# Layer-entry scheduling of the mixer: interleaving the first q projection with the value projection, pulling the next projection ahead of the pending row statistics, and a deeper split-weight ring

A Trainium2 kernel in Tile, reviewed for correctness before it was run.

## The reference

~~~python
import jax, jax.numpy as jnp
from jax import lax
import numpy as np
D_MODEL = 1024
BATCH = 1
SEQ = 512
DEPTH = 2
D_MIX = D_MODEL
ATTN_WIDTH = D_MIX // 2
ATTN_HEAD_DIM = 64
ATTN_HEADS = ATTN_WIDTH // ATTN_HEAD_DIM
DILATED_PATTERNS = ((128, 1), (512, 4), (2048, 16))
ROPE_THETA = 10000.0
MLSTM_WIDTH = D_MIX - ATTN_WIDTH
MLSTM_HEADS = 4
MLSTM_HEAD_DIM = MLSTM_WIDTH // MLSTM_HEADS
MLSTM_CHUNK = 128
MLSTM_CONV = 5
PROJ_COLS = 3 * ATTN_WIDTH + 4 * MLSTM_WIDTH + 4 * MLSTM_HEADS
D_FF = ((8 * D_MODEL // 3 + 255) // 256) * 256
FFN_CONV = 3
NORM_EPS = 1e-6
NEG_INF = -1e30
kernel_name = 'hybrid_dilated_attn_mlstm_convffn'
def rms_norm(x, g):
    xf = x.astype(jnp.float32)
    y = xf * lax.rsqrt(jnp.mean(xf * xf, axis=-1, keepdims=True) + NORM_EPS)
    return (y * g.astype(jnp.float32)).astype(x.dtype)
def depthwise_conv_centred(x, w, b):
    k = w.shape[0]
    pad = k // 2
    s = x.shape[1]
    xp = jnp.pad(x, ((0, 0), (pad, pad), (0, 0)))
    out = xp[:, 0:s] * w[0]
    for j in range(1, k):
        out = out + xp[:, j:j + s] * w[j]
    return out + b
def apply_rotary(t):
    s, dh = t.shape[2], t.shape[3]
    inv_freq = ROPE_THETA ** (-jnp.arange(0, dh, 2, dtype=jnp.float32) / dh)
    ang = jnp.arange(s, dtype=jnp.float32)[:, None] * inv_freq[None, :]
    cos, sin = jnp.cos(ang), jnp.sin(ang)
    t1, t2 = t[..., :dh // 2], t[..., dh // 2:]
    return jnp.concatenate([t1 * cos - t2 * sin, t2 * cos + t1 * sin], axis=-1)
def dilated_window_branch(q, k, v, window, dilation):
    b, h, s, dh = q.shape
    half = window // (2 * dilation)
    blk = half
    n_sub = s // dilation
    nb = -(-n_sub // blk)
    lp = nb * blk
    def to_sub(t):
        return jnp.swapaxes(t.reshape(b, h, n_sub, dilation, dh), 2, 3)
    qs = jnp.pad(to_sub(q), ((0, 0), (0, 0), (0, 0), (0, lp - n_sub), (0, 0)))
    kpad = ((0, 0), (0, 0), (0, 0), (blk, lp - n_sub + blk), (0, 0))
    ks = jnp.pad(to_sub(k), kpad)
    vs = jnp.pad(to_sub(v), kpad)
    def band(t):
        return jnp.concatenate(
            [t[:, :, :, i * blk:i * blk + lp].reshape(b, h, dilation, nb, blk, dh) for i in range(3)], axis=4)
    qb = qs.reshape(b, h, dilation, nb, blk, dh)
    kb, vb = band(ks), band(vs)
    scores = jnp.einsum('bhrnqe,bhrnke->bhrnqk', qb, kb) * (dh ** -0.5)
    qi = jnp.arange(nb)[:, None] * blk + jnp.arange(blk)[None, :]
    ki = jnp.arange(nb)[:, None] * blk - blk + jnp.arange(3 * blk)[None, :]
    off = ki[:, None, :] - qi[:, :, None]
    valid = (jnp.abs(off) <= half) & (ki[:, None, :] >= 0) & (ki[:, None, :] < n_sub)
    scores = jnp.where(valid, scores, NEG_INF)
    m = jnp.max(scores, axis=-1, keepdims=True)
    p = jnp.exp(scores - m)
    den = jnp.sum(p, axis=-1)
    out = jnp.einsum('bhrnqk,bhrnke->bhrnqe', p, vb) / den[..., None]
    lse = m[..., 0] + jnp.log(den)
    out = jnp.swapaxes(out.reshape(b, h, dilation, lp, dh)[:, :, :, :n_sub], 2, 3).reshape(b, h, s, dh)
    lse = jnp.swapaxes(lse.reshape(b, h, dilation, lp)[:, :, :, :n_sub], 2, 3).reshape(b, h, s)
    return out, lse
def dilated_attention(q, k, v):
    outs, lses = [], []
    for window, dilation in DILATED_PATTERNS:
        o, l = dilated_window_branch(q, k, v, window, dilation)
        outs.append(o)
        lses.append(l)
    wts = jax.nn.softmax(jnp.stack(lses, axis=0), axis=0)
    out = wts[0][..., None] * outs[0]
    for i in range(1, len(outs)):
        out = out + wts[i][..., None] * outs[i]
    return out
def mlstm_direction(q, k, v, log_i, log_f):
    b, h, s, dh = q.shape
    ch = MLSTM_CHUNK
    nc = s // ch
    k = k * (dh ** -0.5)
    def chunks(t):
        return jnp.moveaxis(t.reshape(b, h, nc, ch, *t.shape[3:]), 2, 0)
    causal = jnp.tril(jnp.ones((ch, ch), dtype=bool))
    def step(carry, xs):
        c_st, n_st, m_st = carry
        qc, kc, vc, lic, lfc = xs
        bcum = jnp.cumsum(lfc, axis=-1)
        dlog = bcum[..., :, None] - bcum[..., None, :] + lic[..., None, :]
        dlog = jnp.where(causal, dlog, NEG_INF)
        inter = bcum + m_st[..., None]
        m_t = jnp.maximum(inter, jnp.max(dlog, axis=-1))
        sc = jnp.einsum('bhte,bhse->bhts', qc, kc) * jnp.exp(dlog - m_t[..., None])
        g = jnp.exp(inter - m_t)
        num = jnp.einsum('bhts,bhsf->bhtf', sc, vc) + g[..., None] * jnp.einsum('bhte,bhef->bhtf', qc, c_st)
        den = jnp.sum(sc, axis=-1) + g * jnp.einsum('bhte,bhe->bht', qc, n_st)
        h_t = num / jnp.maximum(jnp.abs(den), jnp.exp(-m_t))[..., None]
        b_last = bcum[..., -1]
        wlog = b_last[..., None] - bcum + lic
        m_new = jnp.maximum(b_last + m_st, jnp.max(wlog, axis=-1))
        wexp = jnp.exp(wlog - m_new[..., None])
        decay = jnp.exp(b_last + m_st - m_new)
        c_new = decay[..., None, None] * c_st + jnp.einsum('bhs,bhse,bhsf->bhef', wexp, kc, vc)
        n_new = decay[..., None] * n_st + jnp.einsum('bhs,bhse->bhe', wexp, kc)
        return (c_new, n_new, m_new), h_t
    init = (jnp.zeros((b, h, dh, dh), jnp.float32), jnp.zeros((b, h, dh), jnp.float32),
            jnp.zeros((b, h), jnp.float32))
    _, hs = lax.scan(step, init, (chunks(q), chunks(k), chunks(v), chunks(log_i), chunks(log_f)))
    return jnp.moveaxis(hs, 0, 2).reshape(b, h, s, dh)
def hybrid_mixer(hn, w_in, mlstm_conv_w, mlstm_conv_b, mlstm_gate_b, mlstm_head_g, w_out):
    b, s, _ = hn.shape
    f32 = jnp.float32
    sizes = [ATTN_WIDTH] * 3 + [MLSTM_WIDTH] * 4 + [4 * MLSTM_HEADS]
    split_at = np.cumsum(sizes)[:-1].tolist()
    aq, ak, av, mq, mk, mv, mo, gates = jnp.split(hn @ w_in, split_at, axis=-1)
    def heads(t, n):
        return jnp.transpose(t.astype(f32).reshape(b, s, n, -1), (0, 2, 1, 3))
    q = apply_rotary(heads(aq, ATTN_HEADS))
    k = apply_rotary(heads(ak, ATTN_HEADS))
    v = heads(av, ATTN_HEADS)
    attn = dilated_attention(q, k, v)
    attn = jnp.transpose(attn, (0, 2, 1, 3)).reshape(b, s, ATTN_WIDTH).astype(hn.dtype)
    qk = jax.nn.silu(depthwise_conv_centred(jnp.concatenate([mq, mk], axis=-1), mlstm_conv_w, mlstm_conv_b))
    mq, mk = jnp.split(qk, 2, axis=-1)
    q = heads(mq, MLSTM_HEADS)
    k = heads(mk, MLSTM_HEADS)
    v = heads(mv, MLSTM_HEADS)
    g = (gates + mlstm_gate_b).astype(f32).reshape(b, s, 4, MLSTM_HEADS)
    g = jnp.transpose(g, (2, 0, 3, 1))
    h_fwd = mlstm_direction(q, k, v, g[0], jax.nn.log_sigmoid(g[1]))
    flip = lambda t: jnp.flip(t, axis=2)
    h_bwd = flip(mlstm_direction(flip(q), flip(k), flip(v), flip(g[2]), flip(jax.nn.log_sigmoid(g[3]))))
    hm = h_fwd + h_bwd
    hm = hm * lax.rsqrt(jnp.mean(hm * hm, axis=-1, keepdims=True) + NORM_EPS)
    hm = jnp.transpose(hm, (0, 2, 1, 3)).reshape(b, s, MLSTM_WIDTH)
    mlstm = (hm * mlstm_head_g.astype(f32) * jax.nn.sigmoid(mo.astype(f32))).astype(hn.dtype)
    return jnp.concatenate([attn, mlstm], axis=-1) @ w_out
def conv_ffn(hn, w_up, conv_w, conv_b, w_down):
    u = depthwise_conv_centred(hn @ w_up, conv_w, conv_b)
    gate, val = jnp.split(u, 2, axis=-1)
    return (jax.nn.gelu(gate, approximate=True) * val) @ w_down
def setup_inputs(seed: int = 0) -> dict:
    key = jax.random.key(seed)
    ks = jax.random.split(key, 16)
    def nrm(k, shape, scale):
        return jax.random.normal(k, shape, jnp.float32) * scale
    base = jnp.stack([jnp.zeros((MLSTM_HEADS,), jnp.float32),
                      jnp.linspace(3.0, 6.0, MLSTM_HEADS, dtype=jnp.float32)], axis=0)
    gate_b = (nrm(ks[5], (DEPTH, 2, 2, MLSTM_HEADS), 0.1) + base[None, None]).reshape(DEPTH, 4 * MLSTM_HEADS)
    return {
        'x': nrm(ks[0], (BATCH, SEQ, D_MODEL), 1.0),
        'mix_pre_g': 1.0 + nrm(ks[1], (DEPTH, D_MODEL), 0.02),
        'w_in': nrm(ks[2], (DEPTH, D_MODEL, PROJ_COLS), D_MODEL ** -0.5),
        'mlstm_conv_w': nrm(ks[3], (DEPTH, MLSTM_CONV, 2 * MLSTM_WIDTH), MLSTM_CONV ** -0.5),
        'mlstm_conv_b': nrm(ks[4], (DEPTH, 2 * MLSTM_WIDTH), 0.02),
        'mlstm_gate_b': gate_b,
        'mlstm_head_g': 1.0 + nrm(ks[6], (DEPTH, MLSTM_WIDTH), 0.02),
        'w_out': nrm(ks[7], (DEPTH, D_MIX, D_MODEL), D_MIX ** -0.5),
        'mix_post_g': 1.0 + nrm(ks[8], (DEPTH, D_MODEL), 0.02),
        'ffn_pre_g': 1.0 + nrm(ks[9], (DEPTH, D_MODEL), 0.02),
        'w_up': nrm(ks[10], (DEPTH, D_MODEL, 2 * D_FF), D_MODEL ** -0.5),
        'ffn_conv_w': nrm(ks[11], (DEPTH, FFN_CONV, 2 * D_FF), FFN_CONV ** -0.5),
        'ffn_conv_b': nrm(ks[12], (DEPTH, 2 * D_FF), 0.02),
        'w_down': nrm(ks[13], (DEPTH, D_FF, D_MODEL), D_FF ** -0.5),
        'ffn_post_g': 1.0 + nrm(ks[14], (DEPTH, D_MODEL), 0.02),
    }
def reference(x, mix_pre_g, w_in, mlstm_conv_w, mlstm_conv_b, mlstm_gate_b, mlstm_head_g, w_out,
              mix_post_g, ffn_pre_g, w_up, ffn_conv_w, ffn_conv_b, w_down, ffn_post_g):
    for l in range(DEPTH):
        mixed = hybrid_mixer(rms_norm(x, mix_pre_g[l]), w_in[l], mlstm_conv_w[l], mlstm_conv_b[l],
                             mlstm_gate_b[l], mlstm_head_g[l], w_out[l])
        x = x + rms_norm(mixed, mix_post_g[l])
        ff = conv_ffn(rms_norm(x, ffn_pre_g[l]), w_up[l], ffn_conv_w[l], ffn_conv_b[l], w_down[l])
        x = x + rms_norm(ff, ffn_post_g[l])
    return x
_drawn_inputs = setup_inputs
def setup_inputs(seed=0):
    import zlib
    import numpy as np
    out = dict(_drawn_inputs(seed))
    spreads = {}
    factors = {'mlstm_conv_b': 3.234, 'ffn_post_g': 3.52}
    for name, (base, spread) in spreads.items():
        noise = np.random.default_rng([zlib.crc32(name.encode()), seed]).standard_normal(out[name].shape)
        drawn = base * np.exp(spread * noise) if base else spread * noise
        out[name] = __import__('jax').numpy.asarray(drawn.astype(out[name].dtype))
    for name, factor in factors.items():
        out[name] = (out[name] * factor).astype(out[name].dtype)
    return out
~~~

## The kernel before

This version passed the check below.

Parts that the change does not touch are left out, as marked.

~~~python
from collections import deque
from contextlib import ExitStack
import concourse.bass as bass
import concourse.tile as tile
from concourse import mybir
from concourse._compat import with_exitstack
F32 = mybir.dt.float32
F32R = mybir.dt.float32r
I32 = mybir.dt.int32
AF = mybir.ActivationFunctionType
ALU = mybir.AluOpType
AX = mybir.AxisListType
PSUM = bass.MemoryType.PSUM
P = 128
T = 512
D = 1024
KT = D // P
DEPTH = 2
NT = T // P
FF = 2816
FT = FF // P
EPS = 1e-6
RAW = 3
LINE = 256
RING = 3
HD = 128
KSC = HD ** -0.5
SUM1, ROW1, SUM2, ROW2 = [int(t * 2400) for t in (0.6, 3.3, 2, 8)]
RS = -1024.0 / 27.0
C0, C1 = 5.0029696, -3.3363007
ORDER = ["Vqabk", "aqbkV", "qkVab", "qabkV"]
AR = [.55, None, None, .65]
VC = 2 * P + 16
PC = {}
# ... lines 35 to 39 left out
NPC = _o
CC = {}
# ... lines 42 to 46 left out
NCC = _o
NC0 = CC["tri_f"]
NC1 = CC["rowmask"]
class Lines:
    def __init__(self, pool, small, bufs=1):
        self.pool, self.small, self.bufs = pool, small, bufs
    def tile(self, shape, dtype, bufs=None, **kw):
        bufs = bufs or self.bufs
# ... lines 55 to 57 left out
        if n * 4 < LINE:
            return self.small.tile(shape, dtype, bufs=bufs, **kw)
        if n * 4 % LINE == 0:
            return self.pool.tile(shape, dtype, bufs=bufs, **kw)
        flat = self.pool.tile([shape[0], -(-n * 4 // LINE) * LINE // 4], dtype, bufs=bufs, **kw)[:, 0:n]
        if len(shape) == 2:
            return flat
        names = "abcd"[:len(shape) - 1]
        return flat.rearrange(f"p ({' '.join(names)}) -> p {' '.join(names)}", **dict(zip(names, shape[1:-1])))
@with_exitstack
def tile_hybrid_block(ctx: ExitStack, tc: tile.TileContext, xt, w_in, w_v, w_out, w_up, w_down, par, cst, out):
    nc = tc.nc
    pool = lambda name, **kw: ctx.enter_context(tc.tile_pool(name=name, bufs=1, **kw))
    big, small = pool("big"), pool("small")
    big.tile([P, 32], F32, name="fill")
    small.tile([P, 56], F32, name="fill_small")
    const, sm = Lines(big, small), Lines(big, small, 2)
    base = const
    wraw_p, whi_p, wlo_p = Lines(big, small, RAW), Lines(big, small, RING), Lines(big, small, RING)
    pp = pool("pp", space=PSUM)
    def mm_ps():
        return pp.tile([P, T], F32, tag="mm", bufs=3, name="mm")
    turn_ps = [0]
    def mm4_ps():
        turn_ps[0] += 1
        return o_ps() if turn_ps[0] % 4 == 3 else mm_ps()
    def s_ps():
        return pp.tile([P, T], F32, tag="s", bufs=2, name="s")
    def t_ps():
        return pp.tile([P, T], F32, tag="t", bufs=2, name="t")
    def o_ps():
        return pp.tile([P, T], F32, tag="o", bufs=1, name="o")
    f32v = lambda ap: ap.bitcast(F32)
    def lo_part(dst, src, hi):
        nc.vector.tensor_tensor(out=dst, in0=src, in1=f32v(hi), op=ALU.subtract)
    prm = [const.tile([P, NPC], F32, name=f"par{l}") for l in range(DEPTH)]
    xb = [base.tile([P, 2, T], F32, name=f"x{k}") for k in range(KT // 2)]
    x = [xb[k // 2][:, k % 2, :] for k in range(KT)]
    c0 = const.tile([P, NC0], F32, name="c0")
# ... lines 97 to 99 left out
    ones = const.tile([P, P], F32, name="ones")
    nc.gpsimd.memset(ones, 1.0)
    mean = const.tile([P, 1], F32, name="mean")
    nc.gpsimd.memset(mean, 1.0 / D)
    g05 = {}
    def gains(l):
        g05[l] = const.tile([P, 4], F32, name=f"g05_{l}")
# ... lines 107 to 109 left out
    for l in range(DEPTH):
        of = "".join(o.replace("V", "VV") for o in ORDER) + "mmmm"
        for m in range(28):
            if of[m] == "V":
                moving.add(len(plan))
            if m < 2:
                gated.add(len(plan))
                plan.append(w_v[l, m])
            else:
                plan.append(w_in[l, m])
        for m in range(8):
            plan.append(w_out[l, m])
        for m in range(44):
            plan.append(w_up[l, m])
        for m in range(8):
            plan += [w_down[l, m, :, 0:8, :], w_down[l, m, :, 8:16, :], w_down[l, m, :, 16:22, :]]
# ... lines 126 to 128 left out
    def load_raw():
# ... lines 130 to 134 left out
        raw = wraw_p.tile([P, 4 * VC], F32, tag="wraw", name="wraw")
        raw = raw[:, 0:nk * plan[i].shape[2]].rearrange("p (k m) -> p k m", k=nk)
        nc.sync.dma_start(out=raw, in_=plan[i])
        raw_q.append((raw, nk, i))
    def split_w(alloc=None):
        if not raw_q:
# ... lines 141 to 143 left out
        if i in gated:
            hi, lo = (q.tile([P, 4 * VC], F32R, tag=t, name=t).rearrange("p (k c) -> p k c", k=4)
                      for q, t in ((whi_p, "whi"), (wlo_p, "wlo")))
            nc.scalar.copy(out=hi, in_=raw)
            lo_part(lo, raw, hi)
# ... lines 149 to 152 left out
        while k < nk:
            if alloc is None:
                o = 16 if i in moving else 0
                hi, lo = (q.tile([P, 4 * VC], F32R, tag=t, name=t)[:, o:o + 8 * P].rearrange("p (k c) -> p k c", k=8)
                          for q, t in ((whi_p, "whi"), (wlo_p, "wlo")))
            else:
                hi, lo, n = alloc()
# ... lines 160 to 167 left out
        return parts
    def take():
        return ready.popleft() if ready else split_w()
    def prefetch(n):
        while len(ready) < n and raw_q:
            ready.append(split_w())
    due = []
    clock = [0, None]
    def later(rows, fn):
        due.append((clock[0] + rows, fn))
    def settle(all=False):
        due.sort(key=lambda e: e[0])
        while due and (all or due[0][0] <= clock[0]):
            with tc.issue_after(clock[1]):
                due.pop(0)[1]()
    def mac(ps, w, kk, rhs, first, last, cols=None):
        settle()
        clock[0] += 3 * (T if cols is None else cols.stop - cols.start)
        hi, lo = w[kk]
# ... lines 187 to 192 left out
    class Stream:
        def __init__(self, rate):
            self.normal = rate
            self.gens = deque()
            self.due = 0.0
        def start(self, gen, rate=None):
            self.gens.append((gen, rate or self.normal))
        def step(self):
            while self.gens:
                if next(self.gens[0][0], "end") != "end":
                    return True
                self.gens.popleft()
            return False
# ... lines 206 to 215 left out
    def rsqrt(ms, n):
        y = sm.tile([P, n], F32, tag=f"rs_y{n}", name="rs_y")
        a = sm.tile([P, n], F32, tag=f"rs_a{n}", name="rs_a")
# ... lines 219 to 225 left out
    def rsqrt_cols(ms):
        y = sm.tile([P, 2], F32, tag="rs_y2", bufs=4, name="rs_y")
        a = sm.tile([P, 2], F32, tag="rs_a2", name="rs_a")
# ... lines 229 to 240 left out
    HW_ = T // 2
    halves = [slice(0, HW_), slice(HW_, T)]
    class Stats:
        def __init__(self, own, tag):
            self.own, self.tag = own, tag
            self.acc = sm.tile([P, T], F32, tag="acc", name="acc")
            self.sp = [None, None]
            self.late = []
        def add(self, src, n, hf):
# ... lines 250 to 253 left out
            if hf is None:
                sq = sm.tile([P, T], F32, tag="sq", bufs=1, name="sq")
            else:
                tag = self.tag + ("l" if self.tag == "sqq" and n >= KT - self.own else "")
                sq = sm.tile([P, HW_], F32, tag=tag, bufs=2, name=tag)
# ... lines 259 to 278 left out
        def rstd(self, hf):
            ss = sm.tile([P, 2], F32, tag="ss", bufs=4, name="ss")
# ... lines 281 to 284 left out
    def row_of(r, ps):
        for t in range(2):
            nc.tensor.matmul(out=ps[:, t * P:(t + 1) * P], lhsT=r[:, t:t + 1].broadcast_to([P, P]), rhs=ident_rs,
                             start=True, stop=True)
        return ps
    def act_parts(k):
        hi = base.tile([P, T], F32R, tag=f"xh{k}", name="ah")
        lo = base.tile([P, T], F32R, tag=f"xl{k}", name="al")
        return hi, lo
    def pre_operand(g, k, ops, st, hf):
        parts_of(g, k, ops, hf)
        st.add(x[k][:, slice(0, T) if hf is None else halves[hf]], k, hf)
    def parts_of(g, k, ops, hf):
        cols = slice(0, T) if hf is None else halves[hf]
        hi, lo = ops[k][0][:, cols], ops[k][1][:, cols]
        xk = x[k][:, cols]
        nc.scalar.activation(out=hi, in_=xk, func=AF.Copy, scale=g)
        nc.vector.scalar_tensor_tensor(out=lo, in0=xk, scalar=g, in1=f32v(hi), op0=ALU.mult, op1=ALU.subtract)
    class PreScale:
        def __init__(self, st):
            self.st = st
            self.rt = sm.tile([P, NT], F32, tag="rt", name="rt")
            self.row = base.tile([P, T], F32, tag="prow", name="prow")
# ... lines 308 to 312 left out
        def rows(self, hf):
            if self.ps is None:
                self.ps = s_ps()
            row = row_of(self.r[hf], self.ps[:, halves[hf]])
            with tc.high_priority():
                nc.scalar.copy(out=self.row[:, halves[hf]], in_=row)
            nc.vector.tensor_scalar(self.rt[:, 2 * hf:2 * hf + 2], self.r[hf], 1.0 / RS, None, op0=ALU.mult)
        def go(self, hf, then=lambda: None):
            later(SUM2, lambda: self.sums(hf))
            later(ROW2, lambda: (self.rows(hf), then()))
    class Post:
# ... lines 324 to 330 left out
        def put(self, k, src, cols=slice(0, T)):
            c = PC[self.gname] + k
            nc.scalar.activation(out=self.mg[k][:, cols], in_=src, func=AF.Copy, scale=prm[self.l][:, c:c + 1])
        def sums(self, hf):
            self.st.flush(hf)
# ... lines 336 to 339 left out
        def finish(self, hf):
            cols = halves[hf]
            row = row_of(self.r, s_ps()[:, 0:HW_])
            if not self.final and hf == 0:
                self.st2 = Stats(1, "sqq")
            for k in range(KT):
# ... lines 346 to 352 left out
                else:
# ... lines 354 to 356 left out
                    pre_operand(prm[self.nl][:, c:c + 1], k, self.ops, self.st2, hf)
    def first_group(ws, pss, xp, scale, extra=None):
        for hf in range(2):
            cols = halves[hf]
            for k in range(KT):
                if hf == 1 and k == 0:
                    scale.go(0)
                if extra is not None:
                    extra(k, cols)
                for w, ps in zip(ws, pss):
                    mac(ps[:, cols], w, k, xp[k], k == 0, k == KT - 1, cols)
    def last_tiles(ws, kts, act, post, n0, also=None):
        for hf in range(2):
            for i, w in enumerate(ws):
                ps = mm4_ps()
                n = len(kts)
                for j, k in enumerate(kts):
                    if i == len(ws) - 1 and j == n // 2:
                        post.st.flush(hf)
                        if hf == 1 and also is not None:
                            also()
                    mac(ps[:, 0:HW_], w, k, act[k], j == 0, j == n - 1, halves[hf])
                with tc.high_priority():
                    post.st.add(ps[:, 0:HW_], n0 + i, hf)
                    post.put(n0 + i, ps[:, 0:HW_], halves[hf])
            post.go(hf)
        if post.final:
            settle(True)
    def value_macs(out, xk, w, k, cs):
        hi, lo = w
        for c in cs:
            xh, xl = (t[:, c * P:(c + 1) * P] for t in xk)
            settle()
            clock[0] += 3 * hi.shape[-1]
            nc.tensor.matmul(out=out[c], lhsT=xh, rhs=hi, start=(k == 0), stop=False)
            nc.tensor.matmul(out=out[c], lhsT=xh, rhs=lo, start=False, stop=False)
            clock[1] = nc.tensor.matmul(out=out[c], lhsT=xl, rhs=hi, start=False, stop=(k == KT - 1)).ins
    def mixer_first(l, xp, sp, whole=False):
        ws = [take()["all"] for _ in range(2)]
        vps = [mm_ps() if c < 3 else o_ps() for c in range(4)]
        vout = [t[:, 0:VC] for t in vps]
        scale = PreScale(sp() if callable(sp) else sp)
        row = lambda k: [t[:, k % 4, :] for t in ws[k // 4]]
        if whole:
            for k in range(KT):
                if k == 5:
                    scale.go(0)
                    scale.go(1)
                value_macs(vout, xp[k], row(k), k, range(4))
        else:
            for hf in range(2):
                for k in range(KT):
                    if hf == 1 and k == 0:
                        scale.go(0)
                    value_macs(vout, xp[k], row(k), k, (2 * hf, 2 * hf + 1))
            scale.go(1)
        w = take()
        prefetch(RING - 1)
        ps = s_ps()
        for k in range(KT):
            mac(ps, w, k, xp[k], k == 0, k == KT - 1)
        settle(True)
        return vps, [ps], scale
    def mixer(l, xp, first, mp, post):
        pr = prm[l]
        tri = mp.tile([P, 4 * P], F32, tag="p", bufs=2, name="tri")
        nc.sync.dma_start(out=tri, in_=cst[:, NC0:NC1])
        tb = mp.tile([P, NCC - NC1], F32, name="tb")
        nc.sync.dma_start(out=tb, in_=cst[:, NC1:NCC])
        cc = lambda n, w=128: tb[:, CC[n] - NC1:CC[n] - NC1 + w]
        tris = {n: tri[:, i * P:(i + 1) * P] for i, n in enumerate(("tri_f", "tri_b", "mask_f", "mask_b"))}
        cosr, sinr, biasT, rowmask = cc("cos", T), cc("sin", T), cc("bias", 896), cc("rowmask", 8)
        tri01 = mp.tile([P, 2, P], F32, name="tri01")
        nc.vector.tensor_copy(out=tri01, in_=tri[:, 0:2 * P].rearrange("p (d t) -> p d t", d=2))
        bdm = mp.tile([P, 4, P], F32R, tag="bdm", name="bdm")
        nc.vector.tensor_copy(out=bdm[64:128], in_=cc("ind", 4)[64:128].unsqueeze(2).broadcast_to([64, 4, P]))
        uu = mp.tile([P, P], F32R, name="uu")
        nc.vector.tensor_copy(out=uu[0:64, :], in_=ones[0:64, :])
        st = {}
        cat = {}
        vps, pss, scale = first
        st["rt"], st["row"] = scale.rt, scale.row
        def gates(vps):
            G = mp.tile([P, 4, 16], F32, name="G")
            V = nc.vector
            for c in range(4):
                V.scalar_tensor_tensor(out=G[:, c, :], in0=vps[c][:, 2 * P:VC], scalar=st["rt"][:, c:c + 1],
                                       in1=pr[:, PC["gb"]:PC["gb"] + 16], op0=ALU.mult, op1=ALU.add)
            n32 = lambda nm: mp.tile([P, 2, 4, 4], F32, name=nm)
# ... lines 446 to 452 left out
            nc.scalar.activation(out=e, in_=fg, func=AF.Abs)
            nc.scalar.activation(out=e, in_=e, func=AF.Exp, scale=-1.0)
            V.tensor_scalar(z, e, 2.0, None, op0=ALU.add)
            V.reciprocal(out=z, in_=z)
# ... lines 457 to 467 left out
            fl = lf.rearrange("p d j h -> p (d j h)")
            nc.tensor.matmul(out=bp[:, 0:16], lhsT=tris["tri_f"], rhs=fl[:, 0:16], start=True, stop=True)
            nc.tensor.matmul(out=bp[:, 16:32], lhsT=tris["tri_b"], rhs=fl[:, 16:32], start=True, stop=True)
            nc.tensor.matmul(out=bp[:, 32:64], lhsT=ones, rhs=fl, start=True, stop=True)
            bb = mp.tile([P, 64], F32, name="bb")
            V.tensor_copy(out=bb, in_=bp[:, 0:64])
# ... lines 474 to 476 left out
            U = mp.tile([P, 2, 16], F32, name="U")
# ... lines 478 to 480 left out
            ut = mp.tile([P, P], F32, name="ut")
            V.tensor_copy(out=ut[0:32, :], in_=up[0:32, 0:P])
            V.tensor_copy(out=ut[64:96, :], in_=up[0:32, 0:P])
            cm = mp.tile([32, P], F32, name="cm")
            cb = mp.tile([32, P], F32, tag="gm", name="cb")
# ... lines 486 to 489 left out
            cl = mp.tile([32, 1], F32, name="cl")
# ... lines 491 to 494 left out
            dgm = mp.tile([32, 32], F32, name="dgm")
            V.tensor_scalar(dgm, ident[0:32, 0:32], cl, None, op0=ALU.mult)
            yield
            cp = t_ps()
            nc.tensor.matmul(out=cp[:, 0:32], lhsT=ones[0:32, :], rhs=dgm, start=True, stop=True)
            nc.tensor.transpose(cp[:, 32:64], cm, ident[0:32, 0:32])
            cml = cp[:, 0:32].rearrange("p (d n) -> p d n", d=2)
            cmt = cp[:, 32:64].rearrange("p (d n) -> p d n", d=2)
            mv = mp.tile([P, 2, 16], F32, name="mprev")
            nc.gpsimd.memset(mv, 0.0)
            ml = mp.tile([P, 2, 16], F32, name="mlast")
# ... lines 506 to 511 left out
            ex = mp.tile([P, 3, 2, 16], F32, name="ex")
# ... lines 513 to 521 left out
            mpr = mp.tile([32, 1], F32, name="mpr")
            dj = mp.tile([32, 32], F32, name="dj")
            V.tensor_tensor(out=dj, in0=ident[0:32, 0:32], in1=mv[0:32].rearrange("p d n -> p (d n)"), op=ALU.mult)
            V.tensor_reduce(out=mpr, in_=dj, axis=AX.X, op=ALU.add)
            nm = mp.tile([32, P], F32, name="nm")
            V.tensor_scalar(nm, cm, mpr, -1.0, op0=ALU.max, op1=ALU.mult)
            gm = mp.tile([32, P], F32, tag="gm", name="gm")
            V.tensor_scalar(gm, nm, mpr, None, op0=ALU.add)
            bdg = mp.tile([P, 4, P], F32R, tag="bdg", name="bdg")
            nc.gpsimd.memset(f32v(bdg[64:128]), 0.0)
            for bd, src, place in ((bdm, nm, "Q0"), (bdg, gm, "Q1")):
                full = mp.tile([32, 4, P], F32, tag=place, name="bdfull")
# ... lines 534 to 540 left out
            lo_part(uu[96:128, :], ut[64:96, :], uu[64:96, :])
            st["uu"] = uu
            yield
        def conv_out(ps, i, name):
            u = mp.tile([P, T], F32, tag="cu", bufs=2, name="cu")
            nc.vector.tensor_tensor(out=u, in0=ps, in1=st["row"], op=ALU.mult)
            w = lambda j: pr[:, PC["mcw"] + j * 8 + i:PC["mcw"] + j * 8 + i + 1]
            a = mp.tile([P, T], F32, tag="ca", bufs=2, name="ca")
            nc.scalar.activation(out=a, in_=u, func=AF.Identity, scale=w(2), bias=pr[:, PC["mcb"] + i:PC["mcb"] + i + 1])
            for j in (0, 1, 3, 4):
                s = j - 2
                o_, i_ = (slice(-s, T), slice(0, T + s)) if s < 0 else (slice(0, T - s), slice(s, T))
                nc.vector.scalar_tensor_tensor(out=a[:, o_], in0=u[:, i_], scalar=w(j), in1=a[:, o_],
                                               op0=ALU.mult, op1=ALU.add)
            nc.scalar.activation(out=u, in_=a, func=AF.Tanh, scale=0.5)
            r = mp.tile([P, T], F32, tag=name, name=name)
            nc.vector.scalar_tensor_tensor(out=r, in0=u, scalar=1.0, in1=a, op0=ALU.add, op1=ALU.mult)
            st[name] = r
        def v_out(pss):
            v1 = mp.tile([P, 4, P + 1], F32, tag="v1", name="v1")
            nc.vector.memset(v1[:, :, P:P + 1], 1.0)
            f = mp.tile([P, 4, P], F32, tag="vt", name="vf")
            vs = mp.tile([P, 4, 2, 2, 64], F32R, tag="vs", name="vs")
            if len(pss) == 4:
                for c, ps in enumerate(pss):
                    r = st["rt"][:, c:c + 1]
                    nc.scalar.activation(out=v1[:, c, 0:P], in_=ps[:, 0:P], func=AF.Copy, scale=r)
                    nc.vector.tensor_scalar(f[:, c], ps[:, P:2 * P], r, None, op0=ALU.mult)
            for b, ps in enumerate(pss if len(pss) == 2 else ()):
                cb = slice(2 * b, 2 * b + 2)
                v = ps.rearrange("p (c i f) -> p c i f", c=2, i=2)
                rt = st["rt"][:, cb].unsqueeze(2).broadcast_to([P, 2, P])
                nc.vector.tensor_tensor(out=v1[:, cb, 0:P], in0=v[:, :, 0], in1=rt, op=ALU.mult)
                nc.vector.tensor_tensor(out=f[:, cb], in0=v[:, :, 1], in1=rt, op=ALU.mult)
            fv = f.rearrange("p c (a e) -> p c a e", a=2)
            nc.scalar.copy(out=vs[:, :, :, 0, :], in_=fv)
            lo_part(vs[:, :, :, 1, :], fv, vs[:, :, :, 0, :])
            st["v1"], st["av"] = v1, vs
        def mo_out(ps, h):
            sg = mp.tile([P, T], F32, tag="cu", bufs=2, name="sg")
            nc.vector.tensor_tensor(out=sg, in0=ps, in1=st["row"], op=ALU.mult)
            nc.scalar.activation(out=sg, in_=sg, func=AF.Tanh, scale=0.5)
            nc.vector.tensor_scalar(sg, sg, 1.0, g05[l][:, h:h + 1], op0=ALU.add, op1=ALU.mult)
            nc.vector.tensor_tensor(out=cat[4 + h], in0=cat[4 + h], in1=sg, op=ALU.mult)
        def rot_out(ps, name):
            a = mp.tile([P, T], F32, tag="ca", bufs=2, name="ra")
            b = mp.tile([P, T], F32, tag="cu", bufs=2, name="rb")
            for q in range(4):
                o_ = 32 * (q ^ 1)
                nc.scalar.copy(out=b[32 * q:32 * q + 32, :], in_=ps[o_:o_ + 32, :])
            nc.vector.tensor_tensor(out=a, in0=ps, in1=cosr, op=ALU.mult)
            nc.vector.tensor_tensor(out=b, in0=b, in1=sinr, op=ALU.mult)
            nc.vector.tensor_tensor(out=a, in0=a, in1=b, op=ALU.add)
            A_, B_ = slice(0, 64), slice(64, 128)
            t = [mp.tile([P, T], F32R, tag=name + i, name=name + i) for i in "01"]
# ... lines 596 to 607 left out
        klo = [mp.tile([P, T], F32R, name=f"klo{i}") for i in range(2)]
        nc.gpsimd.memset(f32v(klo[0][64:128]), 0.0)
        nc.gpsimd.memset(f32v(klo[1][0:64]), 0.0)
        def new_cat(k):
            cat[k] = mp.tile([P, T], F32, tag=f"cat{k}", name=f"cat{k}")
            return cat[k]
        def attn(hp):
            qs2, (kh, kl) = st["aq"], st["ak"]
            ct = new_cat(hp)
            def scores(a, qt):
                qs = slice(qt * P, (qt + 1) * P)
                s = s_ps()
                nc.tensor.matmul(out=s, lhsT=qs2[a][:, qs], rhs=kh[a], start=True, stop=False)
                nc.tensor.matmul(out=s, lhsT=qs2[a][:, qs], rhs=kl[a], start=False, stop=True)
                p_ = mp.tile([P, T], F32, tag="p", bufs=2, name="p")
                mx = sm.tile([P, 1], F32, tag="mx", bufs=4, name="mx")
                o_ = 384 - qt * P
                nc.vector.tensor_tensor_reduce(out=p_, in0=s, in1=biasT[:, o_:o_ + T], scale=-0.125, scalar=3e38,
                                               op0=ALU.add, op1=ALU.min, accum_out=mx)
                den = sm.tile([P, 1], F32, tag="den", bufs=4, name="den")
                nc.scalar.activation(out=p_, in_=p_, func=AF.Exp, scale=-1.0, bias=mx, accum_out=den)
                nc.vector.reciprocal(out=den, in_=den)
                nc.scalar.activation(out=p_, in_=p_, func=AF.Copy, scale=den)
                return p_
            def turn(p_, pt, qi):
# ... lines 633 to 642 left out
            for n, (a, qt) in enumerate(units):
# ... lines 644 to 647 left out
                if qt % 2 == 0:
                    pt = (mp.tile([P, 4, 2 * P], F32R, tag="pth", bufs=2, name="pth"),
                          mp.tile([P, 4, 2 * P], F32R, tag="ptl", bufs=2, name="ptl"))
                turn(cur, pt, qt % 2)
                yield
                if qt % 2 == 1:
                    if qt == 1:
                        o = o_ps()
                    ov = o[:, (qt - 1) * P:(qt + 1) * P]
                    vs = st["av"]
                    for i in range(2):
                        for kk in range(4):
                            nc.tensor.matmul(out=ov, lhsT=vs[:, kk, a].rearrange("p i e -> p (i e)"), rhs=pt[i][:, kk, :],
                                             start=(i == 0 and kk == 0), stop=(i == 1 and kk == 3))
                    if qt == 3:
# ... lines 663 to 666 left out
        def mlstm(h):
            q2, k2, v1 = st["mq"], st["mk"], st["v1"]
            em = st["em"].rearrange("p d n -> p (d n)")
            we, de = st["we"], st["de"]
# ... lines 671 to 675 left out
            for d in range(2):
                t = mp.tile([P, 3, P], F32, tag=f"kw{d}", name=f"kw{d}")
                wcol = we[:, d, h:h + 9:4]
                src = tv[:, 0:3, :] if d == 0 else tv[:, 3:0:-1, :]
                nc.vector.tensor_tensor(out=t, in0=src, in1=wcol.unsqueeze(2).broadcast_to([P, 3, P]), op=ALU.mult)
                kw.append(t)
            yield
            cs = []
            for d in range(2):
                dp = o_ps() if d == 0 else t_ps()
                dv = dp[:, 0:387].rearrange("p (j f) -> p j f", j=3)
                for j in range(3):
                    c = j if d == 0 else 3 - j
                    nc.tensor.matmul(out=dv[:, j, :], lhsT=kw[d][:, j, :], rhs=v1[:, c, :], start=True, stop=True)
                t = mp.tile([P, 3, P + 1], F32, tag=f"cs{d}", name=f"cs{d}")
                nc.scalar.copy(out=t[:, 0, :], in_=dv[:, 0, :])
                for j in (1, 2):
                    nc.vector.scalar_tensor_tensor(out=t[:, j, :], in0=t[:, j - 1, :], scalar=de[:, d, 4 * j + h:4 * j + h + 1],
                                                   in1=dv[:, j, :], op0=ALU.mult, op1=ALU.add)
                cs.append(t)
                yield
            sp_ = s_ps()
            for c in range(4):
                s_ = slice(c * P, (c + 1) * P)
                nc.tensor.matmul(out=sp_[:, s_], lhsT=k2[:, s_], rhs=q2[:, s_], start=True, stop=True)
            sm_ = (mp.tile([P, T], F32, name="scf"), mp.tile([P, T], F32, tag="sc", name="scb"))
            for d in range(2):
# ... lines 703 to 706 left out
            W, Q = [], []
            for d in range(2):
                rm = rowmask[:, d * 4 + h:d * 4 + h + 1]
                lu = mp.tile([P, P], F32R, tag="lu", bufs=2, name="lu")
                nc.vector.tensor_scalar(lu, f32v(st["uu"][:, :]), rm, None, op0=ALU.mult)
                ep = s_ps()
                nc.tensor.matmul(out=ep, lhsT=lu, rhs=st["bdm"].rearrange("p c t -> p (c t)"), start=True, stop=True)
                t = mp.tile([P, T], F32, tag=f"W{d}", name=f"W{d}")
                nc.scalar.activation(out=t, in_=ep, func=AF.Exp)
                nc.vector.scalar_tensor_tensor(out=t, in0=t, scalar=3e38, in1=sm_[d], op0=ALU.min, op1=ALU.mult)
                W.append(t)
                yield
                gp_ = s_ps()
                nc.tensor.matmul(out=gp_, lhsT=lu, rhs=st["bdg"].rearrange("p c t -> p (c t)"), start=True, stop=True)
                t = mp.tile([P, T], F32, tag=f"Q{d}", name=f"Q{d}")
                nc.scalar.activation(out=t, in_=gp_, func=AF.Exp)
                nc.vector.scalar_tensor_tensor(out=t, in0=t, scalar=0.5, in1=q2, op0=ALU.mult, op1=ALU.mult)
                Q.append(t)
                yield
            hs = mp.tile([P, 4, P], F32, tag="sc", name="hs")
            ssq = sm.tile([P, 4], F32, tag="ssq", name="ssq")
            for c in range(4):
                s_ = slice(c * P, (c + 1) * P)
                nd = s_ps()
                nv = nd[:, 0:258].rearrange("p (d f) -> p d f", d=2)
                for d in range(2):
                    j = c if d == 0 else 3 - c
                    nc.tensor.matmul(out=nv[:, d, :], lhsT=W[d][:, s_], rhs=v1[:, c, :], start=True, stop=(j == 0))
                    if j:
                        nc.tensor.matmul(out=nv[:, d, :], lhsT=Q[d][:, s_], rhs=cs[d][:, j - 1, :], start=False, stop=True)
                r2 = sm.tile([P, 2], F32, tag="r2", bufs=4, name="r2")
                e2 = em[:, 4 * c + h:29 - 4 * c + h:28 - 8 * c]
                dn = nv[:, :, P]
                nc.vector.tensor_tensor(out=r2, in0=dn, in1=e2, op=ALU.max)
                nc.vector.scalar_tensor_tensor(out=r2, in0=dn, scalar=-1.0, in1=r2, op0=ALU.mult, op1=ALU.max)
                nc.vector.reciprocal(out=r2, in_=r2)
                nc.scalar.activation(out=hs[:, c, :], in_=nv[:, 0, 0:P], func=AF.Copy, scale=r2[:, 0:1])
                nc.vector.scalar_tensor_tensor(out=hs[:, c, :], in0=nv[:, 1, 0:P], scalar=r2[:, 1:2], in1=hs[:, c, :],
                                               op0=ALU.mult, op1=ALU.add)
                jk = mp.tile([P, P], F32, tag="jk", name="jk")
                nc.scalar.activation(out=jk, in_=hs[:, c, :], func=AF.Square, accum_out=ssq[:, c:c + 1])
                yield
            nc.vector.tensor_scalar(ssq, ssq, 1.0 / HD, EPS, op0=ALU.mult, op1=ALU.add)
            r = rsqrt(ssq[:, :], 4)
            nc.vector.tensor_tensor(out=hs, in0=hs, in1=r[:, :].unsqueeze(2).broadcast_to([P, 4, P]), op=ALU.mult)
            yield
            tp = t_ps()
            for c in range(4):
                nc.tensor.transpose(tp[:, c * P:(c + 1) * P], hs[:, c, :], ident)
            nc.scalar.copy(out=new_cat(4 + h), in_=tp)
            yield
        chain = gates(vps)
        next(chain)
        v_out(vps)
        for t in (cosr, sinr):
            nc.vector.tensor_tensor(out=t, in0=t, in1=st["row"], op=ALU.mult)
        prefetch(RING - 1)
        A = Stream(.5)
        M = Stream(.36)
        def proj():
            if pss:
                return pss.pop(0)
            w = take()
            prefetch(RING - 1)
            ps = mm_ps()
            for k in range(KT):
                mac(ps, w, k, xp[k], k == 0, k == KT - 1)
                M.pump()
                A.pump()
            return ps
        def proj_v():
            ws = [take()["all"] for _ in range(2)]
            prefetch(1)
            vps = []
            for c in range(4):
                if c % 2 == 0:
                    vps.append(mm_ps())
                o_ = vps[-1][:, (c % 2) * 2 * P:(c % 2 + 1) * 2 * P]
                for k in range(KT):
                    w = [w[:, 2 * (k % 4):2 * (k % 4) + 2, :].rearrange("p i f -> p (i f)") for w in ws[k // 4]]
                    value_macs({c: o_}, xp[k], w, k, (c,))
                    if k % 2:
                        M.pump()
                        A.pump()
            return vps
        M.start(chain, .6)
        for r in range(4):
            done = set()
            for c in ORDER[r]:
                if c == "V" and r == 0:
                    pass
                elif c == "V":
                    vps = proj_v()
                    M.run()
                    A.run()
                    v_out(vps)
                elif c in "qk":
                    conv_out(proj(), r + 4 * (c == "k"), "m" + c)
# ... lines 805 to 821 left out
        cp = {}
        cat_tags = {0: ("mq", "mk"), 1: ("W0", "Q0"), 2: ("W1", "Q1"), 4: ("bdm", "bdg"), 5: ("ca", "ca"), 6: ("v1", "sc"),
                    7: ("cu", "cu"), 3: ("aq0", "aq1")}
        def cat_parts(k):
            hi, lo = (mp.tile([P, T], F32R, tag=t, bufs=2 if t in ("ca", "cu") else 1, name="cp") for t in cat_tags[k])
# ... lines 827 to 832 left out
        def new_mg(m):
            post.mg[m] = mp.tile([P, T], F32, tag=f"cat{m}", name=f"mg{m}")
# ... lines 835 to 839 left out
        G = 3
        ws = [take() for _ in range(G)]
        pss = [mm_ps() for _ in range(G)]
        spare = [("kw0", "cs0", 3, 1), ("kw1", "cs1", 3, 1), ("lu", "ut", 1, 2), ("lu", "uu", 1, 2)]
        def spare_place():
            *tags, n, bufs = spare.pop(0)
            ts = []
            for t in tags:
                w = P + 1 if t[0] == "c" else P
                ts.append(mp.tile([P, n * w], F32R, tag=t, bufs=1 if t[0] == "u" else bufs, name="wsp").rearrange("p (n m) -> p n m", n=n)[:, :, 0:P])
            return ts + [n]
        for n, k in enumerate(order[:7]):
            for w, ps in zip(ws, pss):
                mac(ps, w, k, cp[k], n == 0, False)
            A.run(2)
            if n == 2:
                ready.append(split_w(spare_place))
        A.run()
        cat_parts(order[7])
        for m in range(G):
            mac(pss[m], ws[m], order[7], cp[order[7]], False, True)
        prefetch(RING)
        for m in range(G):
            wo_done(m, pss[m])
        def late_place():
            return (mp.tile([P, 8, P], F32R, tag="pth", bufs=2, name="pth"),
                    mp.tile([P, 8, P], F32R, tag="ptl", bufs=2, name="ptl"), 8)
        ws = [split_w(late_place) for _ in range(2)]
        for m in range(G, KT - 2):
            w = take()
            ps = o_ps() if m == G else mm_ps()
            prefetch(RING if m == G else RING - 1)
            for n, k in enumerate(order):
                mac(ps, w, k, cp[k], n == 0, n == KT - 1)
            wo_done(m, ps)
        prefetch(RING)
        turn = [0]
        def next_place():
            turn[0] += 1
            if turn[0] == 1:
                t = mp.tile([P, NCC - NC1], F32R, tag="tb", name="wnx")
                return [t[:, i * 7 * P:(i + 1) * 7 * P].rearrange("p (k m) -> p k m", k=7) for i in range(2)] + [7]
            if turn[0] == 2:
                return [mp.tile([P, P], F32R, tag="lu", bufs=2, name="wnx").rearrange("p (k m) -> p k m", k=1) for _ in range(2)] + [1]
            tags = ("p", "p") if turn[0] == 3 else ("ak0", "ak1")
            return [mp.tile([P, 4, P], F32R, tag=t, bufs=2 if t == "p" else 1, name="wnx") for t in tags] + [4]
# ... lines 886 to 890 left out
    FG = 4
# ... lines 892 to 898 left out
    def ffn(l, xp, first, fp, post):
# ... lines 900 to 902 left out
        def conv_out(ps, m, tag):
            u = fp.tile([P, T], F32, tag="u", bufs=2, name="u")
            nc.vector.tensor_tensor(out=u, in0=ps, in1=st["row"], op=ALU.mult)
            w = lambda j: pr[:, PC["fcw"] + j * 44 + m:PC["fcw"] + j * 44 + m + 1]
            a = fp.tile([P, T], F32, tag=tag, bufs=2 if tag == "cg" else 1, name=tag)
# ... lines 908 to 913 left out
        def unit(i, pg, pv):
# ... lines 915 to 918 left out
            hi = fp.tile([P, T], F32R, name=f"hh{i}")
            lo = fp.tile([P, T], F32R, name=f"hl{i}")
# ... lines 921 to 939 left out
        for m in range(KT):
            pl = base if fg_tags[m] == "prow" else fp
            post.mg[m] = pl.tile([P, T], F32, tag=fg_tags[m], bufs=nb.get(fg_tags[m], 1), name=f"fg{m}")
        slots = [0, 1, 2, 3, 6, 7]
        def late_place():
            k = slots.pop(0)
            return (base.tile([P, 4, P], F32R, tag=f"xh{k}", name="wlh"), base.tile([P, 4, P], F32R, tag=f"xl{k}", name="wll"), 4)
# ... lines 947 to 967 left out
        def next_place():
            k = places.pop(0)
            return (fp.tile([P, 4, P], F32R, tag=f"hh{k}", name="wnx"), fp.tile([P, 4, P], F32R, tag=f"hl{k}", name="wnx"), 4)
# ... lines 971 to 995 left out
    ident_rs = const.tile([P, P], F32, name="ident_rs")
# ... lines 997 to 1000 left out
    for l in range(DEPTH):
        with tc.tile_pool(name=f"mix{l}", bufs=1) as mb, tc.tile_pool(name=f"mixs{l}", bufs=1) as ms:
# ... lines 1003 to 1009 left out
        with tc.tile_pool(name=f"ffn{l}", bufs=1) as fb:
# ... lines 1011 to 1051 left out
def kernel(**inputs):
# ... lines 1053 to 1088 left out
    for name, v in (("xt", xt), ("w_in", w_in), ("w_v", w_v), ("w_out", w_out), ("w_up", w_up), ("w_down", w_down),
# ... lines 1090 to 1092 left out
        args.append(nc.dram_tensor(f"in_{name}", v.shape, mybir.dt.from_np(v.dtype), kind="ExternalInput").ap())
    args.append(nc.dram_tensor("out_0_dram", (P, KT, T), F32, kind="ExternalOutput").ap())
# ... lines 1095 to 1100 left out
~~~

## The change

The change keeps TensorE busy at the entry of the second mixer layer, where the row scale of the second token half is not ready yet. The first q projection now runs half by half beside the value projection. The second half's statistics are left pending, and the next projection runs while they are computed. `v_out` is split so that chunks 0 and 1 leave PSUM early and free a bank for that projection, and the split-weight ring gets a fourth slot for the extra live weight.

~~~diff
--- before.py
+++ after.py
@@ -72,9 +72,9 @@
     big.tile([P, 32], F32, name="fill")
     small.tile([P, 56], F32, name="fill_small")
     const, sm = Lines(big, small), Lines(big, small, 2)
     base = const
-    wraw_p, whi_p, wlo_p = Lines(big, small, RAW), Lines(big, small, RING), Lines(big, small, RING)
+    wraw_p, whi_p, wlo_p = Lines(big, small, RAW), Lines(big, small, RING + 1), Lines(big, small, RING + 1)
     pp = pool("pp", space=PSUM)
     def mm_ps():
         return pp.tile([P, T], F32, tag="mm", bufs=3, name="mm")
     turn_ps = [0]
@@ -403,14 +403,19 @@
                     scale.go(0)
                     scale.go(1)
                 value_macs(vout, xp[k], row(k), k, range(4))
         else:
+            wq, q = take(), s_ps()
             for hf in range(2):
                 for k in range(KT):
                     if hf == 1 and k == 0:
                         scale.go(0)
                     value_macs(vout, xp[k], row(k), k, (2 * hf, 2 * hf + 1))
+                    mac(q[:, halves[hf]], wq, k, xp[k], k == 0, k == KT - 1, halves[hf])
+            settle(True)
             scale.go(1)
+            prefetch(RING - 1)
+            return vps, [q], scale
         w = take()
         prefetch(RING - 1)
         ps = s_ps()
         for k in range(KT):
@@ -555,15 +560,19 @@
             nc.scalar.activation(out=u, in_=a, func=AF.Tanh, scale=0.5)
             r = mp.tile([P, T], F32, tag=name, name=name)
             nc.vector.scalar_tensor_tensor(out=r, in0=u, scalar=1.0, in1=a, op0=ALU.add, op1=ALU.mult)
             st[name] = r
-        def v_out(pss):
-            v1 = mp.tile([P, 4, P + 1], F32, tag="v1", name="v1")
-            nc.vector.memset(v1[:, :, P:P + 1], 1.0)
-            f = mp.tile([P, 4, P], F32, tag="vt", name="vf")
-            vs = mp.tile([P, 4, 2, 2, 64], F32R, tag="vs", name="vs")
+        def v_out(pss, cs=(0, 1, 2, 3)):
+            if "half" in st:
+                v1, f = st.pop("half")
+                cs = (2, 3)
+            else:
+                v1 = mp.tile([P, 4, P + 1], F32, tag="v1", name="v1")
+                nc.vector.memset(v1[:, :, P:P + 1], 1.0)
+                f = mp.tile([P, 4, P], F32, tag="vt", name="vf")
             if len(pss) == 4:
-                for c, ps in enumerate(pss):
+                for c in cs:
+                    ps = pss[c]
                     r = st["rt"][:, c:c + 1]
                     nc.scalar.activation(out=v1[:, c, 0:P], in_=ps[:, 0:P], func=AF.Copy, scale=r)
                     nc.vector.tensor_scalar(f[:, c], ps[:, P:2 * P], r, None, op0=ALU.mult)
             for b, ps in enumerate(pss if len(pss) == 2 else ()):
@@ -571,8 +580,12 @@
                 v = ps.rearrange("p (c i f) -> p c i f", c=2, i=2)
                 rt = st["rt"][:, cb].unsqueeze(2).broadcast_to([P, 2, P])
                 nc.vector.tensor_tensor(out=v1[:, cb, 0:P], in0=v[:, :, 0], in1=rt, op=ALU.mult)
                 nc.vector.tensor_tensor(out=f[:, cb], in0=v[:, :, 1], in1=rt, op=ALU.mult)
+            if cs == (0, 1):
+                st["half"] = (v1, f)
+                return
+            vs = mp.tile([P, 4, 2, 2, 64], F32R, tag="vs", name="vs")
             fv = f.rearrange("p c (a e) -> p c a e", a=2)
             nc.scalar.copy(out=vs[:, :, :, 0, :], in_=fv)
             lo_part(vs[:, :, :, 1, :], fv, vs[:, :, :, 0, :])
             st["v1"], st["av"] = v1, vs
@@ -754,8 +767,16 @@
             for c in range(4):
                 nc.tensor.transpose(tp[:, c * P:(c + 1) * P], hs[:, c, :], ident)
             nc.scalar.copy(out=new_cat(4 + h), in_=tp)
             yield
+        if due:
+            v_out(vps, (0, 1))
+            w = take()
+            ps = mm_ps()
+            for k in range(KT):
+                mac(ps, w, k, xp[k], k == 0, k == KT - 1)
+            pss.append(ps)
+            settle(True)
         chain = gates(vps)
         next(chain)
         v_out(vps)
         for t in (cosr, sinr):
~~~

## The check

The check is the build for the chip, then a run in the instruction-level simulator with its race detector on. The run must end, and the outputs must be finite and agree with the reference within bounds. The ways it can end:

A. it passes
B. a data race: two accesses to the same memory (SBUF, PSUM or DRAM) that nothing orders, a PSUM bank conflict among them
C. a semaphore race: a wait that different increments can meet, or an increment or clear that is not ordered with a wait and can change what the wait sees
D. deadlock or hang: instructions wait on each other for ever, whether the build finds the cycle, the simulator stops, or the run times out
E. NaN or inf turns up in an output or on the way
F. wrong values: finite, but they differ from the reference by more than the check allows
G. a read of memory that was never written or still holds another tile's data, or an access out of bounds
H. the build refuses the kernel: no space, an operand or instruction that the hardware rules do not allow, or a check of the builder such as low-precision accumulation
I. the chip stops the program with an error

## The review, before the run

**PSUM `mm` slots (most intricate).** `vps` holds all three `mm` banks plus `o`. The added `ps = mm_ps()` is a fourth `mm` tile, so its first `mac` waits until a `vps` tile is released.
- `v_out(vps, (0, 1))` is not the last reader. `gates` later reads `in0=vps[c][:, 2 * P:VC]`.
- For c = 0 and 1 that read needs only `rt[:, 0:2]`, written by `rows(0)`, which `settle(True)` in `mixer_first` has already traced.
- The pending `rows(1)` is tied behind the new macs by `issue_after`, and it writes `rt[:, 2:4]`, which does not overlap.
- The reads for c = 0 and 1 are therefore ready work and can go ahead of the blocked macs. There is no cycle if SBUF dependencies are tracked by range. If they were tracked per tile or per 256-byte line, this would deadlock.

**PSUM `s` slots (two).** `q` holds one from hf = 0, k = 0 until `conv_out`.
- `finish(1)` borrows the other and gives it back. `scale.ps` then holds it from `rows(0)` to `rows(1)`.
- Formerly `sums(1)` (go(0) + 13056 + 4800 = 17856) came before `rows(0)` (19200). Now `rows(0)` comes first.
- If the unseen `Stats.flush` allocates from `s`, `sums(1)` would find both slots taken and the build would deadlock. If it uses `t`, both of those slots are free. `t` is the more natural choice, but the lines are not shown.

**Clock order.**
- One k step of the new loop is 2·816 + 768 = 2400 rows.
- `finish(1)`, if it is posted with `ROW1` = 7920, falls around k = 3 of hf = 0. That is before any hf = 1 read of `xp`.
- In the added projection `sums(1)` falls at k = 4 (6144 ≥ 4800). `rows(1)` (19200 > 12288) is traced by the closing `settle(True)`.
- `st["row"]` is complete before `cosr`, `sinr` and `conv_out` use it.

**Accumulation in `q`.** The two halves share a bank. The hf = 0 group has stopped before the hf = 1 start clears the written-bits, and the data stay. `first_group` already does the same. The interleaved `value_macs` write other banks. Safe.

**Weight order.** The plan is V, V, q, a, b, k. `mixer_first` takes V, V, q and the mixer takes a. `pss` becomes [q, a], and `proj` pops them in the `Vqabk` order. Safe.

**Weight ring.** V, V, q and a fill four slots. The split of b waits for the first V weight, whose readers are already traced. Safe.

**`v_out` state.** `half` is popped once, and the second call takes chunks 2 and 3. `vs` is built only after all of `f` is written. Later two-tile calls keep the default `cs`, so both chunk pairs and `vs` are still written. With `whole`, `due` is empty and the old path runs.

**Skipped pump.** `proj` returns a without pumping `M`. The gate chain stays first in `M`'s queue, so the consumers queued behind it in `M` still follow it.

**SBUF space.** Each ring slot is 4·272·4 = 4352 bytes, so the change adds 8704 bytes per partition for the whole kernel.
- The base tiles come to about 105 to 107 KB, and the mixer's visible tiles to about 107 KB.
- That is already about 212 to 214 KB before the small tiles, around or above the 212992 bytes that the Trainium skill's SBUF page gives as usable with the descriptor scratch reserved.
- The earlier version built, so the allocator probably has more, up to 229376 bytes. The new total of about 223 to 226 KB would then fit, with little left.
- The FFN phase, with 44 tiles of 2048 bytes, is similar.

**Numerics.** The same products enter each output. Only the column split of q changes.

**Least trust.** The SBUF budget of the deeper ring comes first, then the PSUM tag behind `Stats`. Both depend on lines not shown, and nothing visible contradicts the change.

A 58%, B 2%, C 1%, D 17%, E 1%, F 3%, G 2%, H 15%, I 1%.

Forecast: A.

## The result

The version passed the check. It also gave the right result on a Trainium2 chip.

## An earlier try

An earlier version of this change read memory that it had not written, or went out of bounds:

~~~text
RuntimeError: Attempt to read data for sbuf tensor rt_6300 (id: 980) accessed memory that's potentially conflicting with
  - rt_179 (line 59, id: 55)
~~~

From that version to this one:

~~~diff
--- before.py
+++ after.py
@@ -405,18 +405,19 @@
                 value_macs(vout, xp[k], row(k), k, range(4))
         else:
             wq, q = take(), s_ps()
             for hf in range(2):
                 for k in range(KT):
                     if hf == 1 and k == 0:
                         scale.go(0)
                     value_macs(vout, xp[k], row(k), k, (2 * hf, 2 * hf + 1))
                     mac(q[:, halves[hf]], wq, k, xp[k], k == 0, k == KT - 1, halves[hf])
+            settle(True)
             scale.go(1)
             prefetch(RING - 1)
             return vps, [q], scale
         w = take()
         prefetch(RING - 1)
         ps = s_ps()
         for k in range(KT):
             mac(ps, w, k, xp[k], k == 0, k == KT - 1)
         settle(True)
~~~

## Which parts matter

Each of these was run through the same check:

- the change without its part at lines 76 to 76 (from `wraw_p, whi_p, wlo_p = Lines(big, small, RAW), Lines(big, small, RING)`) of the kernel before: passed the check

## Why

**The first half's row scale, `rt`.** This is the place an earlier try decides.
- The added branch calls `v_out(vps, (0, 1))`, which reads `st["rt"][:, c:c + 1]` for c = 0 and 1. `rows(0)` writes those columns, through `later(ROW2, ...)`.
- `ROW2` is 19200. `scale.go(0)` runs at hf = 1, k = 0, and eight steps of 2·816 + 768 = 2400 rows follow.
- The clock ends exactly 19200 rows later, but `settle()` runs before each addition. The last one, in the `mac` of k = 7, sees 18432 and leaves `rows(0)` in `due`.
- Without the added `settle(True)`, `v_out` is traced before any write of that `rt`. The new tile has then not been written, and the read meets memory that the tool ties to an older `rt`. The earlier try, which lacked only this line, stopped with "rt_6300 ... potentially conflicting with - rt_179".
- The line's place matters too. It stands before `scale.go(1)`, so the second half stays in `due`. After `go(1)` it would empty `due`, and `if due:` would be false. The branch would be skipped and the projection would gain nothing from it (not run).

**The second half's `rt`.** `rows(1)` is traced no later than the `settle(True)` that closes the added branch. `gates(vps)` and the second `v_out(vps)` come after it. That second call finds `half` and takes chunks 2 and 3. Calling `v_out` for all four chunks in the branch would read `rt[:, 2:4]` before its write (not run).

**The fourth `mm` tile.** `vps` holds all three `mm` slots, so the waiter is the first matmul into the added `ps`.
- The holder, `vps[0]`, is written earlier. Its last reader, `in0=vps[c][:, 2 * P:VC]` in `gates`, is traced later than the waiter.
- This resolves because that read for c = 0 needs columns written by `rows(0)`, not the added matmuls or `rows(1)`, which is traced behind them under `issue_after`. Ready work may go ahead of a blocked matmul.
- The build found no cycle. That column-wise dependency tracking on `rt` is what allows it is an inference.

**The `s` slots.** `q` holds one. `scale.ps` holds the other from `rows(0)` until `rows(1)`, and `sums(1)` is traced between them. The pass shows that this interval does not need a third `s` tile at once.

**Accumulation in `q`.** The halves share one bank, but the first group ends at its k = 7 before the second starts. The Trainium skill's page "PSUM — Partial Sum Buffer" says a starting matmul clears written-bits over the bank and leaves the data. Two open halves, with k outside and hf inside, would let the second start clear the bits of the first, whose next matmul would overwrite its partial sum (not run).

**Weights.** The plan order V, V, q, a matches the order of `take()`, and `pss` becomes [q, a] for `proj` to pop.

**The deeper ring.** With the ring left at `RING`, the version also passed. In the added branch, a fourth ring weight is requested only after the matmuls on the two value weights and `q` are traced, so a slot can be handed on. The extra slot is not needed to pass the check, and its 8704 bytes per partition fit.

**Not settled.** No run varies the `v_out` split, the `mm` handover or the `s` order. No timing is shown.

## On a chip

The simulator pass alone leaves open what overlap and timing do on silicon; the PSUM skill page says colliding accesses and wrongly cleared bits can give wrong numbers there. For this version the result reports a right answer on a Trainium2 chip; how many runs that covers is not shown.

## The review in hindsight

The forecast was right. The deciding step was that chunks 0 and 1 need only `rt[:, 0:2]`, "written by `rows(0)`, which `settle(True)` in `mixer_first` has already traced". The earlier try shows that this very line carries the change.

Taking the line as given was sound, since `settle(True)` drains all of `due` whatever the clock. What the review left out is why the line is needed: its own 2400 rows per step give 19200 against a `ROW2` of 19200, with the last `settle()` at 18432.

The SBUF budget of the ring was put first under least trust. Its cost in bytes was worked out, but not that three slots would pass, which the run without that part shows. The concern about the tag behind `Stats` was fair, since those lines are left out; the pass closes it.

## What to carry to other kernels

When a change moves a reader ahead of work that is queued by a clock, compute the clock at the last point where the queue is drained, not at the end of the loop: here the two differ by 768 rows, and in the earlier try the write was still pending. A drain that once covered two pending results may have to be split, with one drain between the first result and its early reader. When a new tile waits for a slot whose last reader is traced later, check that this reader depends on nothing that the new tile's writer produces and on no work that is ordered behind that writer.
